# A change to a kernel

A Trainium2 kernel in raw Bass. Each change is traced through the code before it is run; then its result is given, and at the end why.

## The inputs

From the reference program:

~~~python
D_MODEL = 2048
BATCH = 1
SEQ = 256
DEPTH = 1
HEAD_DIM = 64
N_HEADS_SWA = 16
N_KV_SWA = 2
N_HEADS_FOX = 16
WINDOW = 128
BLOCK = 128
D_FF = 5632
CONV_WIDTH = 3
EPS = 1e-6
D_SWA = N_HEADS_SWA * HEAD_DIM
D_KV_SWA = N_KV_SWA * HEAD_DIM
D_FOX = N_HEADS_FOX * HEAD_DIM
D_MIX = D_SWA + D_FOX
D_IN = D_SWA + 2 * D_KV_SWA + 3 * D_FOX + N_HEADS_FOX
CTX_LEN = 256
GRID_W = 64
N_Q_HEADS = D_MODEL // (2 * HEAD_DIM)
N_KV_HEADS = N_Q_HEADS // 4
ATTN_WIDTH = N_Q_HEADS * HEAD_DIM
KV_WIDTH = N_KV_HEADS * HEAD_DIM
POOL_WINDOWS = (2, 4, 8, 16)
POOL_GROUPS = len(POOL_WINDOWS)
POOL_WIDTH = D_MODEL - ATTN_WIDTH
POOL_GROUP_DIM = POOL_WIDTH // POOL_GROUPS
MIX_WIDTH = ATTN_WIDTH + POOL_WIDTH
IN_WIDTH = ATTN_WIDTH + 2 * KV_WIDTH + POOL_WIDTH
D_FF_2 = 4 * D_MODEL
ROPE_BASE = 10000.0
N_MOD = 6
NEG_INF = -1e30
_drawn_inputs = setup_inputs
def setup_inputs(seed=0):
    out = dict(first_inputs(seed))
    for name, value in second_inputs(seed + 1).items():
        if name != "x":
            out[name + "_2"] = value
    return out
def setup_inputs(seed=0):
    import zlib
    import numpy as np
    out = dict(_drawn_inputs(seed))
    spreads = {}
    factors = {'conv_b': 3.515,
     'ctx_2': 6.005,
     'norm_attn_w_2': 8.0,
     'norm_mlp_w_2': 8.0,
     'b_ada_2': 2.928,
     'attn_sink_2': 8.0,
     'pool_scale_2': 4.858,
     'final_norm_w_2': 2.91}
    for name, (base, spread) in spreads.items():
        noise = np.random.default_rng([zlib.crc32(name.encode()), seed]).standard_normal(out[name].shape)
        drawn = base * np.exp(spread * noise) if base else spread * noise
        out[name] = __import__('jax').numpy.asarray(drawn.astype(out[name].dtype))
    for name, factor in factors.items():
        out[name] = (out[name] * factor).astype(out[name].dtype)
    return out
~~~

## The kernel

This version passes the check below. Parts that the changes do not touch are left out, as marked.

~~~python
from contextlib import ExitStack
import numpy as np
import concourse.bass as bass
from concourse import mybir
F32 = mybir.dt.float32
F32R = mybir.dt.float32r
ALU = mybir.AluOpType
ACT = mybir.ActivationFunctionType
AX_X = mybir.AxisListType.X
P = 128
TOK = 256
NB = TOK // P
D = 2048
KT = D // P
# ... lines 15 to 17 left out
N = 512
CK = N // P
LOADK = 4
STEPK = 2
# ... lines 22 to 25 left out
GV = N // 2
CT1 = FF1 // P
CTS = 2 * CT1
UPS1 = (8, 8, 6)
W_IN2 = 2560
Q2, K2, V2, U2 = 0, 1024, 1280, 1536
KV2 = 4
FF2 = 8192
GROUPS2 = 4
WINDOWS = (2, 4, 8, 16)
PG = 256
# ... lines 37 to 42 stand in the diff
NEG = -1e30
C_ID, C_QS, C_TRI, C_ONE, C_ALI, C_CAU, C_MASK, C_COS, C_SIN, C_END = 0, 128, 136, 264, 392, 776, 1160, 2184, 2312, 2440
SLOPES = 2.0 ** (-8.0 * np.arange(1, HEADS + 1) / HEADS)
PV = DH + 1
BIG = 3e38
PHASES = [("in1", 9, 4), ("out1", 4, 4), ("up1a", 8, 4), ("down1a", 4, 4), ("up1b", 8, 4), ("down1b", 4, 4),
          ("up1c", 6, 4), ("down1c", 4, 3), ("in2", 5, 4), ("out2", 4, 4), ("mlp2", 32, 4)]
FIRST_LOAD, FIRST_EVAC = {}, {}
# ... lines 51 to 58 left out
def constants():
# ... lines 60 to 72 left out
    for b in range(NB):
        q = b * P + p
        t[:, C_MASK + b * N:C_MASK + b * N + TOK] = np.where(np.abs(q - c) <= 128, 0.0, NEG)
        for rc, pos in enumerate((q // 64, q % 64)):
            ang = (pos.astype(np.float32) * freq[None, :]).astype(np.float32)
            for half in range(2):
                at = b * DH + rc * 32 + half * 16
                t[:, C_COS + at:C_COS + at + 16] = np.cos(ang)
                t[:, C_SIN + at:C_SIN + at + 16] = np.sin(ang) * (-1.0 if half == 0 else 1.0)
# ... lines 82 to 87 left out
def build(nc, a):
# ... lines 89 to 120 left out
    h_hi = place("h_hi", [P, KT, TOK], "h", dt=F32R)
    h_lo = place("h_lo", [P, KT, TOK], "h", 16 * KB_, F32R)
    a_hi = place("a_hi", [P, KT, TOK], "act", dt=F32R)
    a_lo = place("a_lo", [P, KT, TOK], "act", 16 * KB_, F32R)
# ... lines 125 to 168 left out
    ident, qscale = consts[:, 0:P], consts[:, P:P + 8]
# ... lines 170 to 172 left out
    premix = small("premix", [P, KT])
    convw = small("convw", [P, 4, CTS])
    bada = small("bada", [P, 96])
    adac = small("adac", [P, 8, KT])
    silu = small("silu", [P, 2, KT])
    comb = small("comb", [P, KT])
    combc = small("combc", [P, KT])
    ones_col = small("ones_col", [P, 1])
    ones_again = small("ones_again", [P, 1])
# ... lines 182 to 203 left out
    G = ctx.enter_context(nc.psum_tensor("G", [P, 4, N], F32))
    T = ctx.enter_context(nc.psum_tensor("T", [P, 4, N], F32))
    def sem(name):
        return ctx.enter_context(nc.semaphore(name))
    x_in = [sem(f"x_in{g}") for g in range(4)]
    pre_in, pre_turned, pre_ready, pre_hi = sem("pre_in"), sem("pre_turned"), sem("pre_ready"), sem("pre_hi")
    table_in, vec_in, vec2_in, misc_in = sem("table_in"), sem("vec_in"), sem("vec2_in"), sem("misc_in")
    raw_full = [sem(f"raw_full{i}") for i in range(8)]
    hi_ready, lo_ready, step_done = sem("hi_ready"), sem("lo_ready"), sem("step_done")
    bank_evac = sem("bank_evac")
    turned, up_read = sem("turned"), sem("up_read")
    base_ready, tap1, gelu_done, conv_used, a_first, a_ready = (
        sem("base_ready"), sem("tap1"), sem("gelu_done"), sem("conv_used"), sem("a_first"), sem("a_ready"))
    vec_turned, vec2_turned, cols_ready, cols2_ready, silu_e = (
        sem("vec_turned"), sem("vec2_turned"), sem("cols_ready"), sem("cols2_ready"), sem("silu_e"))
# ... lines 219 to 224 stand in the diff
    x_new, crossed, block_done = sem("x_new"), sem("crossed"), sem("block_done")
    vchain = sem("vchain")
    row_full, x_again, ctx_in, tab1_in, tab2_in, pool_in, final_in = (
        sem("row_full"), sem("x_again"), sem("ctx_in"), sem("tab1_in"), sem("tab2_in"), sem("pool_in"), sem("final_in"))
    y_zero, v_ones, va_ready, vb_ready, v2_ready = (
        sem("y_zero"), sem("v_ones"), sem("va_ready"), sem("vb_ready"), sem("v2_ready"))
    z_ready, e_ready, e1_ready, l_ready, lf_ready, c_done, c_ready = (
        sem("z_ready"), sem("e_ready"), sem("e1_ready"), sem("l_ready"), sem("lf_ready"), sem("c_done"), sem("c_ready"))
    qk_turned, qk_act, qk_dve = sem("qk_turned"), sem("qk_act"), sem("qk_dve")
    s_ready, es_in, masked, es_ready, p_ready, pt_turned, pt_act, pt_dve, pt_used, o_evac = (
        sem("s_ready"), sem("es_in"), sem("masked"), sem("es_ready"), sem("p_ready"), sem("pt_turned"),
        sem("pt_act"), sem("pt_dve"), sem("pt_used"), sem("o_evac"))
    dup_ready, rope_done, pooled_mm, pooled_ev = (
        sem("dup_ready"), sem("rope_done"), sem("pooled_mm"), sem("pooled_ev"))
    g_turned, g_copied, g_stored = sem("g_turned"), sem("g_copied"), sem("g_stored")
    out_ready, out_act, out_stored = sem("out_ready"), sem("out_act"), sem("out_stored")
    row_summed, row_added = sem("row_summed"), sem("row_added")
# ... lines 242 to 260 left out
    def bank(q):
        return T[:, q % 4, :]
# ... lines 263 to 268 left out
    def accs(q):
        if q == ADA_RUNS[ADA_LAST][0]:
            return [ada_acc5[:]]
        return [ada_third[:] if i == 2 else ada_acc[:, i] for i in ADA_ORDER[q][1]]
# ... lines 273 to 275 left out
    NARROW = 7
    def qk1(t, n=1):
        return qk1a[:, t:t + n, :] if t < 12 else qk1b[:, t - 12:t - 12 + n, :]
    def tt(pair):
        return T[:, 2 * pair:2 * pair + 2, :].rearrange("p a (j n) -> p (a j) n", n=TOK)
    block = ctx.enter_context(nc.Block())
    @block.sync
    def _(sp):
        def x_piece(g):
            sp.dma_start(x[:, :, g * N:g * N + N], tokens(a["x"])[:, :, g * N:g * N + N]).then_inc(x_in[g], 16)
        def load(l, src, d=0):
            for half in range(2):
                s = 2 * l + half
                if s >= 8:
                    sp.wait_ge(lo_ready, s - 7 + 2 * d)
                for k in range(2):
                    if len(src.shape) == 4:
                        dst, part = raw[:, s % 8, :, GV * k:GV * k + GV], src[:, STEPK * half:STEPK * half + STEPK, k, :]
                    else:
                        dst, part = raw[:, s % 8, k, 0:src.shape[2]], src[:, STEPK * half + k, :]
                    sp.dma_start(dst, part).then_inc(raw_full[s % 8], 16)
        def chunk(l, w, col, d=0, width=N, t0=0, loads=4):
            for k in range(loads):
                load(l + k, w[:, bass.ds(t0 + LOADK * k, LOADK), bass.ds(col, width)], d)
# ... lines 300 to 330 left out
        for k, col in enumerate((0, N, K2, U2, U2 + N)):
            chunk(l0 + 4 * k, w_in2, col)
# ... lines 333 to 336 left out
        with sp.Fori(0, GROUPS2) as g:
            for c in range(4):
                chunk(l0 + 4 * c, w_up2, g * (4 * N) + c * N, g * 32)
            for c in range(4):
                for k in range(4):
                    load(l0 + 16 + 4 * c + k,
                         w_down2[:, bass.ds(g * KT + LOADK * k, LOADK), c * N:c * N + N], g * 32)
        for b in range(NB):
            for half in range(2):
                cols = slice(half * 1024, half * 1024 + 1024)
                sp.wait_ge(out_ready, 2 * b + half + 1)
                sp.wait_ge(out_act, 2 * b + half + 1)
# ... lines 349 to 351 left out
    def _(pool):
# ... lines 353 to 369 left out
        def ada(run):
            q, first, count = ADA_RUNS[run]
            part, n = ADA_ORDER[q][0], ADA_BASE[run]
            def tile(t, half, wait):
                if wait is not None:
                    pool.wait_ge(ada_used, wait)
                pool.dma_start(ada_tiles(run)[:, half, :],
                               w_ada[:, bass.ds(t + first // 2, 1), part * D + half * ADA_HALF:part * D + (half + 1) * ADA_HALF]
                               .rearrange("p a n -> p (a n)")).then_inc(ada_full[half], 16)
# ... lines 379 to 399 left out
        pool.wait_ge(o_evac, 16)
        pool.wait_ge(squared, SQUARED["out1b"])
        load_row(a["post_mix_g"])
        pool.wait_ge(prep_turned, PREP["out1"] + UNITS)
        pool.dma_start(x[:], tokens(a["x"])).then_inc(x_again, 16)
        ada(2)
        ada(3)
        pool.wait_ge(x_new, X_NEW["up1"] + UNITS)
# ... lines 408 to 417 stand in the diff
        pool.wait_ge(h_ready, PREP["ctx"] + UNITS)
        pool.dma_start(tab2[:], a["table"][:, C_MASK:C_END]).then_inc(tab2_in, 16)
        pool.wait_ge(bank_evac, FIRST_EVAC["in2"] + 6)
        pool.memset(vx2[:], 1.0).then_inc(v_ones, 1)
        pool.wait_ge(bank_evac, FIRST_EVAC["out2"])
        pool.dma_start(pool_a[:], a["pool_table"].rearrange("p b (g t) -> p b g t", g=4)).then_inc(pool_in, 16)
        pool.dma_start(pool_w[:], a["pool_w_2"][0].rearrange("g (c p) d -> p g c d", p=P)).then_inc(pool_in, 16)
        pool.wait_ge(g_stored, 16)
# ... lines 426 to 436 left out
    def _(act):
        act.dma_start(consts[:], a["table"][:, C_ID:C_TRI]).then_inc(table_in, 16)
        act.dma_start(stage[0:KT, 6, :], a["pre_mix_g"][0].rearrange("(t p) -> t p", p=P)).then_inc(pre_in, 16)
# ... lines 440 to 451 left out
        def sqrt_table():
            act.activation(unused[:], ones_col[:], ACT.Sqrt)
# ... lines 454 to 458 left out
        def high(name, q, gain, hi, k0=0):
            act.wait_ge(prep_turned, PREP[name] + q + 1)
            if gain is None:
                ins = act.activation(pair_of(hi, q), bank(q), ACT.Copy)
            else:
                for j in range(2):
                    k = 2 * q + j
                    ins = act.activation(hi[:, k, :], bank(q)[:, TOK * j:TOK * j + TOK], ACT.Copy,
                                         scale=gain[:, k - k0:k - k0 + 1])
# ... lines 468 to 479 left out
        def hi(s, d=0, width=N):
# ... lines 481 to 483 left out
            act.activation(w_hi[:, s % 4, :, 0:width], raw[:, s % 8, :, 0:width],
# ... lines 485 to 489 left out
        def body(s, d=0, post=None, n=8):
            his(s + 3, 3, d)
            if post:
                post[0]()
            his(s + 6, 1, d)
            if post:
                post[1]()
            his(s + 7, n - 4, d)
        def evac(dst, parity, func=ACT.Copy, width=N, s=None, d=0, scaled=False):
            act.wait_ge(step_done, s + d)
            for b in range(NB):
                scale = rstdx[:, b:b + 1] if scaled else 1.0
                act.activation(dst(b), G[:, 2 * parity + b, 0:width], func, scale=scale).then_inc(bank_evac, 1)
        act.wait_ge(table_in, 16)
        act.activation(unused[:], ident[:, 0:1], ACT.Exp)
        act.wait_ge(pre_ready, 1)
        s0 = 2 * FIRST_LOAD["in1"]
# ... lines 507 to 534 left out
        s0 = 2 * FIRST_LOAD["in1"]
        def in1_evac(n):
            width = W_IN1 - 8 * N if n == NARROW else N
# ... lines 538 to 595 left out
        for j in range(HEADS):
# ... lines 597 to 599 left out
            act.activation(pt1[:, 2 * j % 4, :], T[:, 0, 0:3 * P], ACT.Copy).then_inc(pt_act, 1)
# ... lines 601 to 608 left out
        s0 = 2 * FIRST_LOAD["out1"]
# ... lines 610 to 673 left out
        def post1(u, tile, du=0, dt=0):
            def taps():
                act.wait_ge(turned, u + 1 + du)
                if u >= 1:
                    act.wait_ge(conv_used, u + du)
# ... lines 679 to 683 left out
            def gelu():
                act.wait_ge(up_read, u + 1 + du)
# ... lines 686 to 727 left out
        for g, n in zip("abc", UPS1):
            s0, u0 = 2 * FIRST_LOAD["up1" + g], UP0["up1" + g]
# ... lines 730 to 746 left out
            s0, per = 2 * FIRST_LOAD["down1" + g], 8 if n == 8 else 6
# ... lines 748 to 769 left out
        s0 = 2 * FIRST_LOAD["in2"]
# ... lines 771 to 777 left out
        for k, col in enumerate((0, N, K2, U2, U2 + N)):
# ... lines 779 to 812 left out
        for j in range(HEADS):
            for i in range(2):
# ... lines 815 to 818 left out
                act.activation(pt2[:, u % 4, :], T[:, i, :], ACT.Copy).then_inc(pt_act, 1)
            if j + 2 < HEADS:
                exps2(j + 2)
        for g in range(4):
            act.wait_ge(pooled_mm, g + 1)
            act.activation(pooled[:, 2 * g:2 * g + 2, :], G[:, g, :].rearrange("p (a n) -> p a n", a=2),
                           ACT.Copy).then_inc(pooled_ev, 1)
        s0 = 2 * FIRST_LOAD["out2"]
# ... lines 827 to 831 left out
        for c in range(4):
            if c == 0:
                his(s0 + 7, 4)
            else:
                if c == 3:
                    sqrt_table()
                body(s0 + 8 * c, n=7 if c == 3 else 8)
# ... lines 839 to 843 left out
        begin(2 * FIRST_LOAD["mlp2"], lambda q: high_shifted("up2", q, comb, adac[:, 3, :], h_hi))
        s0, u0 = 2 * FIRST_LOAD["mlp2"], UP0["mlp2"]
        def post2(u, du):
            def square():
                act.wait_ge(turned, u + 1 + du)
                act.wait_ge(a_ready, u + du)
                act.activation(conv[:], tt(0), ACT.Square).then_inc(up_read, 1)
            return square, lambda: None
        def group2(s, u, d, du, begun=False, last=False):
            for c in range(4):
                if c == 0 and begun:
                    his(s + 8, 3)
                else:
                    body(s + 8 * c, d, post2(u + c - 1, du) if c else None)
                up_evac(c, s + 8 * c + 8, d, ACT.Relu)
            for c in range(4):
                body(s + 32 + 8 * c, d, None if c else post2(u + 3, du))
                if last and c:
                    new_squares("final")(c - 1)
        group2(s0, u0, 0, 0, begun=True)
        with act.Fori(0, GROUPS2 - 2) as g:
            group2(s0 + 64, u0 + 4, g * 64, g * 4)
        group2(s0 + 64 * (GROUPS2 - 1), u0 + 4 * (GROUPS2 - 1), 0, 0, last=True)
# ... lines 867 to 876 left out
    def _(dve):
        chain = [0]
        def link(ins):
            chain[0] += 1
            ins.then_inc(vchain, 1)
            dve.wait_ge(vchain, chain[0])
        def lo(s, d=0, width=N):
# ... lines 884 to 886 left out
            dve.tensor_tensor(w_lo[:, s % 4, :, 0:width], raw[:, s % 8, :, 0:width],
                              w_hi[:, s % 4, :, 0:width].bitcast(F32), ALU.subtract).then_inc(lo_ready, 1)
# ... lines 889 to 891 left out
        def ada_op(run, k, d=0, dt=0):
            q, first, _ = ADA_RUNS[run]
            half, n = k % 2, ADA_BASE[run] + k
            dve.wait_ge(ada_full[half], 16 * (n // 2 + 1) + dt * 16)
            if n:
                dve.wait_ge(ada_used, n + d)
            for c, acc in enumerate(accs(q)):
                if first + k < 2 and run != ADA_LAST:
                    ins = dve.tensor_scalar(acc[:, half, :], ada_w[:, half, :], silu[:, c, 0:1], None, ALU.mult)
                else:
                    ins = dve.scalar_tensor_tensor(out=acc[:, half, :], in0=ada_tiles(run)[:, half, :],
                                                   scalar=silu[:, c, bass.ds(dt + (first + k) // 2, 1)],
                                                   in1=acc[:, half, :], op0=ALU.mult, op1=ALU.add)
            ins.then_inc(ada_used, 1)
        def first_finish(c):
            dve.wait_ge(ada_summed, c + 1)
            src = G[:, 3, 0:KT] if c else T[:, 3, 0:KT]
            dve.tensor_tensor(adac[:, 6 * c, :], src, bada[:, 0:KT], ALU.add).then_inc(first_read, 1)
            if c:
# ... lines 911 to 924 stand in the diff
            raw_sums = ssq[:, cols] if keep is None else keep
            link(dve.tensor_reduce(raw_sums, sums[:, :, parts], AX_X, ALU.add))
            dve.tensor_scalar(ssq[:, cols], raw_sums, 1.0 / width, EPS, ALU.mult, ALU.add).then_inc(mean_ready, 1)
            if meanwhile is not None:
                meanwhile()
            dve.wait_ge(root_ready, k + 1)
            dve.reciprocal(dst, ssq[:, 4 + at:4 + at + NB]).then_inc(rstd_ready, 1)
            dve.wait_ge(rstd_ready, k + 1)
# ... lines 933 to 939 left out
        def low(name, q, gain, hi, lo_out, k0=0):
            dve.wait_ge(prep_hi, PREP[name] + q + 1)
            if gain is None:
                ins = dve.tensor_tensor(pair_of(lo_out, q), bank(q), pair_of(hi, q).bitcast(F32), ALU.subtract)
            else:
                for j in range(2):
                    k = 2 * q + j
                    ins = dve.scalar_tensor_tensor(out=lo_out[:, k, :], in0=bank(q)[:, TOK * j:TOK * j + TOK],
                                                   scalar=gain[:, k - k0:k - k0 + 1], in1=hi[:, k, :].bitcast(F32),
# ... lines 949 to 953 left out
        dve.memset(ones_col[:], 1.0)
        dve.wait_ge(pre_turned, 1)
        dve.tensor_copy(premix[:], G[:, 3, 0:KT]).then_inc(pre_ready, 1)
        dve.wait_ge(pre_ready, 1)
        s0 = 2 * FIRST_LOAD["in1"]
        def first_low(q):
            low("in1", q, premix, h_hi, h_lo)
        def silu_columns():
# ... lines 962 to 964 left out
            link(dve.tensor_scalar(flat, flat, 1.0, None, ALU.add))
            link(dve.reciprocal(flat, flat))
            link(dve.tensor_tensor(flat, flat, gains[:, 0:32], ALU.mult))
        def in1_tile(k):
            half = k % 2
            dve.wait_ge(ada_full[half], 16 * (k // 2 + 1))
            for c in range(2):
                ins = dve.scalar_tensor_tensor(out=ada_acc[:, c, half, :], in0=ada_w[:, half, :],
                                               scalar=silu[:, c, k // 2:k // 2 + 1],
                                               in1=ada_acc[:, c, half, :], op0=ALU.mult, op1=ALU.add)
            ins.then_inc(ada_used, 1)
            dve.wait_ge(ada_used, k + 1)
# ... lines 977 to 981 left out
        dve.tensor_copy(gains[:], G[:, 3, P:P + 120]).then_inc(cols_ready, 1)
# ... lines 983 to 997 left out
        def first_vectors():
            dve.wait_ge(vec2_turned, 1)
            dve.tensor_copy(convw[:].rearrange("p a b -> p (a b)"), T[:, 1, 0:4 * CTS])
            dve.tensor_copy(bada[:], T[:, 2, 0:96]).then_inc(cols2_ready, 1)
# ... lines 1002 to 1006 left out
            dve.tensor_tensor(select[:], ident[:, 0:HEADS], ident[:, 32:32 + HEADS], ALU.add)
        def forget():
            dve.wait_ge(bank_evac, 2 * NARROW + 2)
            for b in range(NB):
                ins = dve.tensor_tensor(ct8[:, b, :], p1[:, b, FB:FB + HEADS], bforget[:], ALU.add)
# ... lines 1012 to 1015 left out
        def forget_exp():
            dve.wait_ge(e_ready, 1)
            dve.tensor_scalar(lf[:], lf[:], 1.0, None, ALU.add).then_inc(e1_ready, 1)
# ... lines 1019 to 1022 left out
        def forget_rows():
# ... lines 1024 to 1029 left out
            for c0, n in ((0, P), (P, TOK)):
                ins = dve.scalar_tensor_tensor(out=cT[32:48, c0:c0 + n], in0=T[32:48, 3, 0:n], scalar=-1 / SCALE,
# ... lines 1032 to 1052 left out
        def sinks(j, heads, sink):
            dve.wait_ge(masked, heads)
            dve.tensor_tensor(es[:, j % 4, :].rearrange("p (i k) -> p i k", k=NB),
                              nm[:, j % 4, :].rearrange("p (i k) -> p i k", k=NB),
                              sink.unsqueeze(2).broadcast_to([P, 2, NB]), ALU.add).then_inc(es_in, 1)
# ... lines 1058 to 1090 left out
        for j in range(HEADS):
# ... lines 1092 to 1094 left out
            dve.tensor_copy(pt1[:, (2 * j + 1) % 4, :], T[:, 1, 0:3 * P]).then_inc(pt_dve, 1)
# ... lines 1096 to 1110 left out
        s0 = 2 * FIRST_LOAD["out1"]
# ... lines 1112 to 1124 left out
        def weighed(c, b):
            dve.tensor_tensor(y[:, b, c * N:c * N + N], G[:, 2 * (c % 2) + b, :], row[:, c * N:c * N + N],
# ... lines 1127 to 1145 left out
        def residual(q, z=None):
            cols = slice(q * UCOLS, q * UCOLS + UCOLS)
            for b in range(NB):
                src = y[:, b, cols] if z is None else z(b)
                ins = dve.scalar_tensor_tensor(out=x[:, b, cols], in0=src, scalar=rstd[:, b:b + 1], in1=x[:, b, cols],
                                               op0=ALU.mult, op1=ALU.add)
            ins.then_inc(x_new, 1)
        def begin(s, rows, low):
# ... lines 1154 to 1165 left out
            rows(7)
            low(4)
            lo(s + 3)
            low(5)
            lo(s + 4)
            low(6)
            lo(s + 5)
            low(7)
# ... lines 1174 to 1183 stand in the diff
                    post[1]()
                elif not post or k >= 4:
                    left = n - k if not post else n - max(k, 4)
                    for _ in range(-(-len(adas) // left)):
                        ada_op(*adas.pop(0))
        def post1(u, tile, a_tile, du=0, dt=0):
            def taps():
                dve.wait_ge(base_ready, u + 1 + du)
                for tap in (1, 0):
                    k = 2 - tap
                    for j in range(CK):
                        t = (tile + j) if j < 2 else (CT1 + tile + j - 2)
                        ins = dve.scalar_tensor_tensor(out=conv[:, j, k:TOK], in0=tt(0)[:, j, 0:TOK - k],
                                                       scalar=convw[:, tap, bass.ds(t + dt, 1)], in1=conv[:, j, k:TOK],
                                                       op0=ALU.mult, op1=ALU.add)
                    if tap:
                        ins.then_inc(tap1, 1)
                        dve.wait_ge(tap1, u + 1 + du)
                ins.then_inc(up_read, 1)
            def product():
                hi, lo_ = (t[:, bass.ds(a_tile + dt, 2), :] for t in (a_hi, a_lo))
                dve.wait_ge(gelu_done, u + 1 + du)
                dve.tensor_tensor(prod[:], conv[:, 0:2, :], conv[:, 2:4, :], ALU.mult).then_inc(conv_used, 1)
                dve.wait_ge(conv_used, u + 1 + du)
                dve.tensor_copy(hi, prod[:]).then_inc(a_first, 1)
                dve.wait_ge(a_first, u + 1 + du)
                dve.tensor_tensor(lo_, prod[:], hi.bitcast(F32), ALU.subtract).then_inc(a_ready, 1)
            return taps, product
        def down_evac(c, e, d=0):
            dve.wait_ge(step_done, e + d)
            for b in range(NB):
                dve.tensor_tensor(y[:, b, c * N:c * N + N], y[:, b, c * N:c * N + N], G[:, 2 * (c % 2) + b, :],
                                  ALU.add).then_inc(bank_evac, 1)
# ... lines 1217 to 1226 left out
        def cross(c, b, z):
            link(dve.tensor_tensor_reduce(out=conv[:, 0:2, :].rearrange("p a b -> p (a b)"), in0=z, in1=x[:, b, c * N:c * N + N],
                                          scale=2.0, scalar=0.0, op0=ALU.mult, op1=ALU.add,
                                          accum_out=dots[:, 1, b, c:c + 1]))
        def down_body(s, c):
# ... lines 1232 to 1238 left out
            elif c == 2:
# ... lines 1240 to 1242 left out
                dve.tensor_copy(grow[:], T[0:16, 3, 0:P]).then_inc(g_copied, 1)
# ... lines 1244 to 1247 left out
                los(s + 4, 2)
                times_row(2)
                lo(s + 6)
                for q in range(UNITS):
                    ctx_scale(q)
                lo(s + 7)
        ctx_scale = scale_rows(cx, cx, lambda q, b: rstdc[:, b:b + 1])
        def combine(dst, norm, part):
# ... lines 1256 to 1269 stand in the diff
                dve.wait_ge(y_zero, 1)
            if n == 8:
                with dve.Fori(0, n - 1) as i:
                    body(s0 + 8, i * 8, post1(u0, tile, 0, i, i * 2),
                         adas=[(run_up, first + k, i * each, i * (each // 2)) for k in range(each)])
            else:
                for c in range(1, n):
                    body(s0 + 8 * c, 0, post1(u0 + c - 1, tile + 2 * c - 2, 2 * c - 2),
                         adas=[(run_up, first + each * (c - 1) + k) for k in range(each)])
            tile += 2 * n
            s0, per = 2 * FIRST_LOAD["down1" + g], 8 if n == 8 else 6
            for c in range(4):
                if n == 6 and c:
# ... lines 1283 to 1293 stand in the diff
            else:
                dve.wait_ge(step_done, 2 * FIRST_LOAD["in2"])
            dve.tensor_tensor(y[:, b, 3 * N:4 * N], y[:, b, 3 * N:4 * N], G[:, 2 + b, :], ALU.add).then_inc(bank_evac, 1)
            dve.wait_ge(bank_evac, FIRST_EVAC["in2"] - NB + b + 1)
            dve.tensor_tensor(u_buf[:, b, :], y[:, b, 3 * N:4 * N], row[:, 3 * N:4 * N], ALU.mult).then_inc(crossed, 1)
            dve.wait_ge(crossed, 3 + b + 1)
            cross(3, b, u_buf[:, b, :])
        root("y2", rstd[:, 0:NB])
        dve.wait_ge(squared, SQUARED["in2"])
        r = rstd[:, 0:NB]
        link(dve.tensor_reduce(sums[:], dots[:].rearrange("p k b c -> p (k b) c"), AX_X, ALU.add))
        for more in (sums[:, NB:2 * NB], xx[:]):
            for b in range(NB):
                ins = dve.scalar_tensor_tensor(out=sums[:, b:b + 1], in0=sums[:, b:b + 1], scalar=r[:, b:b + 1],
                                               in1=more[:, b:b + 1], op0=ALU.mult, op1=ALU.add)
            link(ins)
# ... lines 1310 to 1321 left out
        def rotate(b, first, heads, done):
            cols = slice(DH * first, DH * (first + heads))
# ... lines 1324 to 1326 left out
            for s in range(2):
                ins = dve.tensor_tensor(rot5[:, :, :, s, :], qk5[:, :, :, 1 - s, :],
                                        sin[:, b, :, s, :].unsqueeze(1).broadcast_to([P, heads, 2, 16]), ALU.mult)
            link(ins)
            link(dve.tensor_tensor(qk, qk, cos[:, b, :].unsqueeze(1).broadcast_to([P, heads, DH]), ALU.mult))
            dve.tensor_tensor(qk, qk, rot[:, 0:heads, :], ALU.add).then_inc(rope_done, 1)
# ... lines 1333 to 1337 left out
        s0 = 2 * FIRST_LOAD["in2"]
# ... lines 1339 to 1358 left out
        def masks2(j):
            t, k = j // 2, j % 2
            dve.wait_ge(s_ready, HEADS + j + 1)
            for i in range(2):
# ... lines 1363 to 1366 left out
                dve.tensor_tensor_reduce(out=sm2[:, u % 4, :], in0=G[:, u % 4, :], in1=tab2[:, MASK2 + N * k:MASK2 + N * k + N],
                                         scale=-SCALE, scalar=nsink[:, 1, h:h + 1], op0=ALU.add, op1=ALU.min,
# ... lines 1369 to 1381 left out
        s0 = 2 * FIRST_LOAD["out2"]
# ... lines 1383 to 1387 left out
        for c in range(4):
# ... lines 1389 to 1394 left out
            if c < 3:
# ... lines 1396 to 1399 left out
                dve.tensor_tensor(x[:, :, cols], x[:, :, cols], y[:, :, cols], ALU.add).then_inc(x_new, 1)
            else:
                combine(comb, NORM_M, 4)
                for b in range(NB):
# ... lines 1404 to 1409 left out
                    dve.tensor_tensor(x[:, b, cols], x[:, b, cols], y[:, b, cols], ALU.add).then_inc(x_new, 1)
# ... lines 1411 to 1413 left out
        def post2(u, c, du):
            def split():
                dve.wait_ge(up_read, u + 1 + du)
                dve.tensor_copy(a_hi[:, 4 * c:4 * c + 4, :], conv[:]).then_inc(a_first, 1)
                dve.wait_ge(a_first, u + 1 + du)
# ... lines 1419 to 1421 left out
        def group2(s, u, d, du, first=0, dk=0, dt=0, begun=False, last=False):
            for c in range(4):
                body(s + 8 * c, d, post2(u + c - 1, c - 1, du) if c else None,
                     adas=[(ADA_LAST, first + 2 * c + k, dk, dt) for k in range(2)], k0=5 if begun and c == 0 else 0)
            if begun:
                dve.wait_ge(y_zero, 3)
            for c in range(4):
                body(s + 32 + 8 * c, d, None if c else post2(u + 3, 3, du))
# ... lines 1430 to 1439 left out
                else:
                    gated(c)
                    for b in range(NB):
# ... lines 1443 to 1448 left out
                        dve.tensor_tensor(x[:, b, cols], x[:, b, cols], y[:, b, cols], ALU.add).then_inc(x_new, 1)
                        dve.wait_ge(x_new, X_NEW["final"] + 3 + b + 1)
                        weighed_out(cols, slice(b, b + 1))
        def gated(c):
            cols = slice(c * N, c * N + N)
            link(dve.tensor_tensor(y[:, :, cols], y[:, :, cols], row[:, cols].unsqueeze(1).broadcast_to([P, NB, N]), ALU.mult))
            ins = dve.tensor_tensor(x[:, :, cols], x[:, :, cols], y[:, :, cols], ALU.add)
# ... lines 1456 to 1458 left out
            else:
                link(ins)
# ... lines 1461 to 1466 left out
        def g_row(half):
            dve.wait_ge(row_full, 64)
            dve.wait_ge(row_summed, half + 1)
            for c in (2 * half, 2 * half + 1):
                ins = dve.tensor_tensor(row[:, c * N:c * N + N], row[:, c * N:c * N + N], T[:, 2 + c % 2, :], ALU.add)
            ins.then_inc(row_added, 1)
            dve.wait_ge(row_added, half + 1)
        s0, u0 = 2 * FIRST_LOAD["mlp2"], UP0["mlp2"]
        dve.wait_ge(y_zero, 2)
        group2(s0, u0, 0, 0, begun=True)
        with dve.Fori(0, GROUPS2 - 2) as g:
            group2(s0 + 64, u0 + 4, g * 64, g * 4, 8, g * 8, g * 4)
        group2(s0 + 64 * (GROUPS2 - 1), u0 + 4 * (GROUPS2 - 1), 0, 0, 8 * (GROUPS2 - 1), last=True)
# ... lines 1480 to 1485 left out
    def _(pe):
        def step(s, parity, acts, kt, first, last, ready=None, d=0, width=N):
            pe.wait_ge(hi_ready, s + 1 + d)
            pe.wait_ge(lo_ready, s + 1 + d)
            if ready is not None:
                pe.wait_ge(*ready)
            for j in range(STEPK):
                wh, wl = w_hi[:, s % 4, j, 0:width], w_lo[:, s % 4, j, 0:width]
                for n, (hi, lo) in enumerate(acts):
                    for b in range(NB):
                        out = G[:, 2 * (parity if n == 0 else 1) + b, 0:width]
                        ah, al = hi[:, kt + j, b * P:b * P + P], lo[:, kt + j, b * P:b * P + P]
                        f, l = first and j == 0, last and j == STEPK - 1
                        pe.matmul(out, ah, wh, start=f, stop=False)
# ... lines 1500 to 1509 stand in the diff
        H, A = [(h_hi, h_lo)], [(a_hi, a_lo)]
        def turn(name, src, q):
            if name in NORMED:
                if name != "up2":
                    pe.wait_ge(xn_act, NORMED[name] + q + 1)
                pe.wait_ge(xn_dve, NORMED[name] + q + 1)
            if name == "up1":
# ... lines 1517 to 1521 left out
            for j in range(2):
                for b in range(NB):
                    mm = pe.transpose(bank(q)[:, TOK * j + b * P:TOK * j + b * P + P],
                                      src[:, b, (2 * q + j) * P:(2 * q + j + 1) * P], ident)
            mm.then_inc(prep_turned, 1)
        def turns(name, src, first=0, last=UNITS):
            for q in range(first, last):
                turn(name, src, q)
        def begin(name, src, s, parity, ready):
            turns(name, src, 0, 3)
            steps(s, 0, 1, parity, H, ready)
            turns(name, src, 3, 5)
            steps(s, 1, 2, parity, H, ready)
            turns(name, src, 5, 7)
            steps(s, 2, 3, parity, H, ready)
            turns(name, src, 7, 8)
        def last_steps(s, acts, kt, ready):
            for k in range(2):
                pe.wait_ge(hi_ready, s + k + 1)
                pe.wait_ge(lo_ready, s + k + 1)
                pe.wait_ge(*ready(kt // STEPK + k))
            for b in range(NB):
                for k in range(2):
                    for j in range(STEPK):
                        wh, wl = w_hi[:, (s + k) % 4, j, :], w_lo[:, (s + k) % 4, j, :]
                        hi, lo = acts
                        ah, al = (t[:, kt + STEPK * k + j, b * P:b * P + P] for t in (hi, lo))
                        last = k == 1 and j == STEPK - 1
                        pe.matmul(G[:, 2 + b, :], ah, wh, start=False, stop=False)
                        pe.matmul(G[:, 2 + b, :], ah, wl, start=False, stop=False)
                        mm = pe.matmul(G[:, 2 + b, :], al, wh, start=False, stop=last)
                    if b == 1:
# ... lines 1554 to 1574 stand in the diff
        pe.wait_ge(table_in, 16)
        keep_busy(2)
        turns("in1", x, 0, 1)
        pe.wait_ge(pre_in, 16)
        pe.transpose(G[:, 3, 0:KT], stage[0:KT, 6, :], ident[0:KT, 0:KT]).then_inc(pre_turned, 1)
        turns("in1", x, 1, 4)
        pe.wait_ge(pre_ready, 1)
        pe.wait_ge(vec_in, 16 * 9)
        pe.transpose(G[:, 3, P:P + 120], stage[0:120, 0, :], ident[0:120, 0:120]).then_inc(vec_turned, 1)
        keep_busy(6)
        s0, r = 2 * FIRST_LOAD["in1"], prepped("in1")
        steps(s0, 0, 2, 0, H, r)
        turns("in1", x, 4, 6)
        steps(s0, 2, 3, 0, H, r)
        turns("in1", x, 6, 8)
        steps(s0, 3, 8, 0, H, r)
# ... lines 1591 to 1593 left out
        def turn1_qk(g):
# ... lines 1595 to 1601 left out
            for j, col in enumerate(QK[4 * g:4 * g + 4]):
                for b in range(NB):
                    src = p1[:, b, col:col + P] if col >= 0 else dup1[:, b, -1 - col].rearrange("p a d -> p (a d)")
                    mm = pe.transpose(tt(g % 2)[:, j, b * P:b * P + P], src, ident)
            mm.then_inc(qk_turned, 1)
        def in1_steps(n, k0, k1):
            steps(s0 + 8 * n, k0, k1, n % 2, H, r, 2 * (n - 1), width=W_IN1 - 8 * N if n == NARROW else N)
        in1_steps(1, 0, 3)
        pe.wait_ge(vec2_in, 16 * 5)
        for k in range(4):
            pe.transpose(T[:, 1, k * CTS:(k + 1) * CTS], stage[0:CTS, 1 + k, :], ident[0:CTS, 0:CTS])
        pe.transpose(T[:, 2, 0:96], stage[0:96, 5, :], ident[0:96, 0:96]).then_inc(vec2_turned, 1)
# ... lines 1614 to 1618 left out
        def scores1(j):
# ... lines 1620 to 1625 left out
            if j >= 8:
                for n in (2 * j, 2 * j + 1):
                    h = n - HEADS
                    pe.matmul(G[:, (n + 2) % 4, 0:3 * P], select[:, h:h + 1].broadcast_to([P, P]), cT[:], start=True, stop=False)
            for blk, (c0, w) in enumerate(((0, P), (P, 2 * P))):
                for i in range(2):
# ... lines 1632 to 1635 left out
                    mm = pe.matmul(G[:, (n + 2) % 4, c0:c0 + w], qk1(q)[rows, 0, P * blk:P * blk + P], qk1(k)[rows, 0, 0:w],
                                   start=j < 8, stop=j < 8 or blk == NB - 1)
            mm.then_inc(s_ready, 1)
# ... lines 1639 to 1644 left out
        pe.matmul(T[0:48, 3, 0:TOK], lf48[:, 0, :], tab1[:, TRI:TRI + TOK], start=True, stop=False)
        pe.matmul(T[0:48, 3, P:TOK], lf48[:, 1, :], tab1[:, TRI:TRI + P], start=False, stop=True).then_inc(c_done, 1)
# ... lines 1647 to 1650 left out
        def turn_p(n, src, width):
            pe.wait_ge(p_ready, n + 1)
            for c in range(width // P):
                mm = pe.transpose(T[:, n % 2, P * c:P * c + P], src[:, P * c:P * c + P], ident)
            mm.then_inc(pt_turned, 1)
# ... lines 1656 to 1661 left out
        def pv1(j):
# ... lines 1663 to 1672 left out
            for i in range(2):
                n = 2 * j + i
                v = n // 8 if n < HEADS else 2 + n - HEADS
                out = T[:, 2 + j % 2, 2 * PV * i:2 * PV * i + 2 * PV]
# ... lines 1677 to 1705 left out
        s0, e0, r = 2 * FIRST_LOAD["out1"], FIRST_EVAC["out1"], prepped("out1")
        steps(s0, 0, 1, 0, H, r)
        turns("out1", o1, 4, 6)
        steps(s0, 1, 2, 0, H, r)
        turns("out1", o1, 6, 8)
        steps(s0, 2, 8, 0, H, r)
        pe.wait_ge(ada_col, 1)
        steps(s0 + 8, 0, 8, 1, H, r)
        steps(s0 + 16, 0, 8, 0, H, r, e0 + 2)
        steps(s0 + 24, 0, 6, 1, H, r, e0 + 4)
        last_steps(s0 + 30, H[0], 12, r)
        def turn_up(u, e, d=0, du=0, de=0):
            pe.wait_ge(bank_evac, e + de)
            if u >= 1:
                pe.wait_ge(up_read, u + du)
            for j in range(CK):
# ... lines 1722 to 1760 stand in the diff
        begin("in2", y, s0, 0, r)
        steps(s0, 3, 8, 0, H, r)
        for q in range(UNITS):
            turn("ctx", cx, q)
            step(s0 + 8 + q, 1, H, STEPK * q, q == 0, q == 7, None)
        pe.wait_ge(bank_evac, e0 + 4)
        for k in range(8):
            step(s0 + 16 + k, 0, H + A, STEPK * k, k == 0, k == 7, (h_ready, PREP["ctx"] + k + 1))
        def turn_qk(g):
# ... lines 1770 to 1772 left out
            for j in range(4):
                for b in range(NB):
# ... lines 1775 to 1780 left out
                    mm = pe.transpose(out, src, ident)
            mm.then_inc(qk_turned, 1)
        steps(s0 + 24, 0, 8, 0, H, r, e0 + 6)
# ... lines 1784 to 1786 left out
        steps(s0 + 32, 0, 4, 1, H, r, e0 + 8)
# ... lines 1788 to 1790 left out
        steps(s0 + 32, 4, 8, 1, H, r)
        pe.wait_ge(bank_evac, e0 + 10)
# ... lines 1793 to 1795 left out
        def scores2(j):
# ... lines 1797 to 1801 left out
            for i in range(2):
                rows = slice(DH * i, DH * i + DH)
                mm = pe.matmul(G[:, (2 * j + i) % 4, :], q2t[rows, t, P * blk:P * blk + P], k2t[rows, t // 2, :],
                               start=True, stop=True)
            mm.then_inc(s_ready, 1)
# ... lines 1807 to 1812 left out
        def pv2(j):
# ... lines 1814 to 1816 left out
            for i in range(2):
# ... lines 1818 to 1820 left out
                for c in range(4):
                    mm = pe.matmul(T[:, 2 + t % 2, at_:at_ + PV], pt2[:, u % 4, P * c:P * c + P], vx2[:, c, t // 2, :],
                                   start=c == 0, stop=c == 3)
                mm.then_inc(pt_used, 1)
# ... lines 1825 to 1827 left out
        for g in range(4):
            for c in range(2):
                for b in range(NB):
                    mm = pe.matmul(G[:, g, TOK * c:TOK * c + TOK], p2[:, b, U2 + PG * g + P * c:U2 + PG * g + P * c + P],
                                   pool_a[:, b, g, :], start=b == 0, stop=b == NB - 1)
            mm.then_inc(pooled_mm, 1)
# ... lines 1834 to 1836 left out
        def mix(q):
            g = q - 4
            pe.wait_ge(h_ready, PREP["out2"] + q - 3)
            for dt in range(2):
                for c in range(2):
                    mm = pe.matmul(bank(q)[:, TOK * dt:TOK * dt + TOK], pool_w[:, g, c, P * dt:P * dt + P], pooled[:, 2 * g + c, :],
                                   start=c == 0, stop=c == 1)
            mm.then_inc(prep_turned, 1)
        s0, e0, r = 2 * FIRST_LOAD["out2"], FIRST_EVAC["out2"], prepped("out2")
# ... lines 1846 to 1854 left out
        def row_sum(half):
            pe.wait_ge(ada_used, ADA_END[ADA_RUNS[ADA_LAST][0]])
            if half:
                pe.wait_ge(row_added, half)
            for c in range(2):
                mm = pe.matmul(T[:, 2 + c, :], ones_col[:].broadcast_to([P, P]), ada_acc5[:, half, c * N:c * N + N],
                               start=True, stop=True)
            mm.then_inc(row_summed, 1)
        s0, e0, u0, r = 2 * FIRST_LOAD["mlp2"], FIRST_EVAC["mlp2"], UP0["mlp2"], prepped("up2")
        def group2(s, e, u, d=0, de=0, du=0, begun=2, last=False):
            def ready(k):
# ... lines 1866 to 1882 left out
        group2(s0, e0, u0, begun=3)
# ... lines 1884 to 1905 left out
~~~

## The check

Each version is built for the chip and then run in the instruction-level simulator with its race detector on. The run must end, and the outputs must be finite and agree with the reference within bounds. A version can fail by a data race, a semaphore race, a deadlock, NaN or inf, wrong values, a read of memory that it has not written, or a refusal by the build. The simulator fills memory that was never written with NaN and refuses most reads of bytes that still belong to an earlier tile. The race detector takes semaphore waits and drains, with what follows from them, as order. Queue order serves between TensorE's matmuls and transposes, except in the row-tile case below; on another engine it does not order a compute instruction's write after an earlier compute instruction's read, whatever the distance. It also counts as data races, when nothing orders them, two engines on one PSUM bank and 32-partition quadrant, reads included; two matmuls from different row tiles of one tiling mode into one bank and quadrant; and two Pool instructions in which different Q7 cores both read or both write the same 16 partitions, the cores being counted from each operand's start partition. A wait on an engine's compute instruction covers its earlier compute instructions. Most reads of SBUF or PSUM bytes last written under another tensor's name are refused, padding included.

## Change 1, to the kernel above

~~~diff
--- before.py
+++ after.py
@@ -37,6 +37,7 @@
 ADA_HALF = 1024
 ADA_ORDER = ((0, (0, 1)), (3, (2,)), (1, (0, 1)), (4, (2,)), (2, (0,)), (5, (0,)))
 ADA_RUNS = ((0, 0, 32), (2, 0, 2), (2, 2, 12), (1, 0, 2), (1, 2, 30), (2, 14, 16), (2, 30, 2), (3, 0, 32), (4, 0, 16), (4, 16, 16), (5, 0, 32))
+ADA_SUMS = ((1, 0), (2, 0), (2, 1), (3, 0), (4, 0))
 ADA_LAST = len(ADA_RUNS) - 1
 ADA_BASE = [sum(r[2] for r in ADA_RUNS[:n]) for n in range(len(ADA_RUNS))]
 ADA_END = [max(b + r[2] for b, r in zip(ADA_BASE, ADA_RUNS) if r[0] == q) for q in range(len(ADA_ORDER))]
@@ -219,6 +220,7 @@
     ada_full = [sem("ada_full0"), sem("ada_full1")]
     ada_used, ada_summed, ada_col, ada_zero, first_read = (
         sem("ada_used"), sem("ada_summed"), sem("ada_col"), sem("ada_zero"), sem("first_read"))
+    ada_turned, ada_folded = sem("ada_turned"), sem("ada_folded")
     squared, mean_ready, root_ready, rstd_ready = sem("squared"), sem("mean_ready"), sem("root_ready"), sem("rstd_ready")
     xn_act, xn_dve, prep_turned, tmp_act, tmp_dve, prep_hi, h_ready = (
         sem("xn_act"), sem("xn_dve"), sem("prep_turned"), sem("tmp_act"), sem("tmp_dve"), sem("prep_hi"), sem("h_ready"))
@@ -408,10 +410,10 @@
         pool.memset(y[:], 0.0).then_inc(y_zero, 1)
         for run in range(4, 9):
             ada(run)
-        pool.wait_ge(ada_col, 4)
+        pool.wait_ge(ada_col, 5)
         load_row(a["post_ffn_g"])
         ada(9)
-        pool.wait_ge(ada_col, 5)
+        pool.wait_ge(ada_col, 6)
         pool.dma_start(cx, tokens(a["ctx_2"])).then_inc(ctx_in, 16)
         pool.wait_ge(g_copied, 1)
         pool.dma_start(ada_rows.rearrange("r (t p) -> t (r p)", p=P), grow[:]).then_inc(g_stored, 16)
@@ -911,14 +913,17 @@
                 dve.memset(ones_again[:], 1.0).then_inc(ada_col, 1)
                 dve.wait_ge(ada_col, 1)
                 dve.wait_ge(first_read, 2)
-        def ada_finish(q):
-            dve.wait_ge(ada_summed, q + 2)
-            part, bufs = ADA_ORDER[q]
-            dve.tensor_tensor(adac[:, part, :], T[:, 3, 0:KT], bada[:, KT * part:KT * part + KT], ALU.add)
-            if len(bufs) == 2:
-                dve.tensor_tensor(adac[:, 6 + part, :], T[:, 3, KT:2 * KT], bada[:, KT * part:KT * part + KT], ALU.add)
-            dve.memset(ones_again[:], 1.0).then_inc(ada_col, 1)
-            dve.wait_ge(ada_col, q + 1)
+        def ada_fold(v, half):
+            q, c = ADA_SUMS[v]
+            part = ADA_ORDER[q][0]
+            col = adac[:, part + 6 * c, 8 * half:8 * half + 8]
+            dve.wait_ge(ada_turned, 2 * v + half + 1)
+            dve.tensor_reduce(col, T[:, 2:4, :].rearrange("p a (t n) -> p (a t) n", n=P), AX_X, ALU.add).then_inc(ada_folded, 1)
+            if half:
+                dve.wait_ge(ada_folded, 2 * v + 2)
+                link(dve.tensor_tensor(adac[:, part + 6 * c, :], adac[:, part + 6 * c, :], bada[:, KT * part:KT * part + KT], ALU.add))
+                dve.memset(ones_again[:], 1.0).then_inc(ada_col, 1)
+                dve.wait_ge(ada_col, v + 2)
         def root(name, dst, width=D, at=0, parts=slice(0, 4), keep=None, sums=sq, meanwhile=None):
             k, cols = STAT[name], slice(at, at + NB)
             dve.wait_ge(squared, SQUARED[name])
@@ -1174,10 +1179,12 @@
             lo(s + 6)
             lo(s + 7)
         begin(2 * FIRST_LOAD["up1a"], residual, lambda q: low("up1", q, gains[:, PRE_FFN:], h_hi, h_lo))
-        def body(s, d=0, post=None, n=8, adas=(), k0=0):
+        def body(s, d=0, post=None, n=8, adas=(), k0=0, fold=None):
             adas = list(adas)
             for k in range(k0, n):
                 lo(s + 3 + k, d)
+                if fold is not None and k in (3, 5):
+                    ada_fold(fold, k // 5)
                 if post and k == 2:
                     post[0]()
                 elif post and k == 3:
@@ -1256,14 +1263,12 @@
             link(dve.tensor_scalar(dst[:], adac[:, part, :], 1.0, None, ALU.add))
             link(dve.tensor_tensor(dst[:], dst[:], gains[:, norm:norm + KT], ALU.mult))
         tile = 0
-        for g, n, run_up, run_down, fin_up, fin_down in (("a", 8, 4, 5, None, 1), ("b", 8, 7, 8, 2, 3),
-                                                         ("c", 6, 9, None, None, 4)):
+        for g, n, run_up, run_down, fold_up, fold_down in (("a", 8, 4, 5, None, {1: 0}), ("b", 8, 7, 8, 1, {1: 2, 2: 3}),
+                                                           ("c", 6, 9, None, None, {0: 4})):
             s0, u0 = 2 * FIRST_LOAD["up1" + g], UP0["up1" + g]
             first, each = {"a": (2, 4), "b": (4, 4), "c": (1, 3)}[g]
             begun = {"a": [(3, 0), (3, 1)], "b": [(6, 0), (6, 1)], "c": []}[g]
-            body(s0, adas=begun + [(run_up, k) for k in range(first)], k0=5 if g == "a" else 0)
-            if fin_up is not None:
-                ada_finish(fin_up)
+            body(s0, adas=begun + [(run_up, k) for k in range(first)], k0=5 if g == "a" else 0, fold=fold_up)
             if g == "a":
                 root("up1", rstdx[:], keep=xx[:])
                 link(dve.tensor_scalar(xx[:], xx[:], D * EPS, None, ALU.add))
@@ -1283,11 +1288,9 @@
                     down_body(s0 + per * c, c)
                 else:
                     body(s0 + per * c, 0, post1(u0 + n - 1, tile - 2, 2 * n - 2) if c == 0 else None, per,
-                         adas=[(run_down, 4 * c + k) for k in range(4)] if run_down is not None else ())
+                         adas=[(run_down, 4 * c + k) for k in range(4)] if run_down is not None else (), fold=fold_down.get(c))
                 if n == 8 or c < 3:
                     down_evac(c, s0 + per * c + per)
-                if c == 0 and fin_down is not None:
-                    ada_finish(fin_down)
         for b in range(NB):
             if b == 0:
                 dve.wait_ge(block_done, 2)
@@ -1500,10 +1503,12 @@
                         pe.matmul(out, ah, wl, start=False, stop=False)
                         mm = pe.matmul(out, al, wh, start=False, stop=l)
             mm.then_inc(step_done, 1)
-        def steps(s, k0, k1, parity, acts, ready, e=None, d=0, de=0, per=8, width=N):
+        def steps(s, k0, k1, parity, acts, ready, e=None, d=0, de=0, per=8, width=N, fold=None):
             if k0 == 0 and e is not None and not (isinstance(e, int) and e <= 0):
                 pe.wait_ge(bank_evac, e + de)
             for k in range(k0, k1):
+                if fold is not None and k in (3, 5):
+                    ada_turn(fold, k // 5)
                 step(s + k, parity, acts, STEPK * k, k == 0, k == per - 1, ready(k), d, width)
         def prepped(name):
             return lambda k: (h_ready, PREP[name] + k + 1)
@@ -1554,21 +1559,22 @@
                         mm.then_inc(step_done, 1)
                 if b == 0:
                     mm.then_inc(block_done, 1)
-        def ada_part(q, c, out):
-            for t in range(KT):
-                mm = pe.matmul(out[:, t:t + 1], accs(q)[c][:, t // 8, (t % 8) * P:(t % 8 + 1) * P],
-                               ones_col[:], start=True, stop=True)
-            if q == 0 or c == len(accs(q)) - 1:
-                mm.then_inc(ada_summed, 1)
-        def ada_sum(q):
-            pe.wait_ge(ada_used, ADA_END[q])
-            if q >= 1:
-                pe.wait_ge(ada_col, q)
-            for c in range(len(accs(q))):
-                ada_part(q, c, T[:, 3, KT * c:KT * c + KT])
+        def ada_turn(v, half):
+            q, c = ADA_SUMS[v]
+            if half == 0:
+                pe.wait_ge(ada_used, ADA_END[q])
+                pe.wait_ge(ada_col, v + 1)
+            else:
+                pe.wait_ge(ada_folded, 2 * v + 1)
+            for t in range(8):
+                mm = pe.transpose(T[:, 2 + t // 4, (t % 4) * P:(t % 4 + 1) * P], accs(q)[c][:, half, t * P:t * P + P], ident)
+            mm.then_inc(ada_turned, 1)
         def first_sum(c):
             pe.wait_ge(ada_used, ADA_END[0])
-            ada_part(0, c, G[:, 3, 0:KT] if c else T[:, 3, 0:KT])
+            out = G[:, 3, 0:KT] if c else T[:, 3, 0:KT]
+            for t in range(KT):
+                mm = pe.matmul(out[:, t:t + 1], accs(0)[c][:, t // 8, (t % 8) * P:(t % 8 + 1) * P], ones_col[:], start=True, stop=True)
+            mm.then_inc(ada_summed, 1)
         def keep_busy(n):
             for _ in range(n):
                 pe.transpose(G[:, 2, 0:P], ident, ident)
@@ -1722,39 +1728,36 @@
                 for b in range(NB):
                     mm = pe.transpose(tt(0)[:, j, b * P:b * P + P], u_buf[:, b, P * j:P * j + P], ident)
             mm.then_inc(turned, 1)
-        for g, n, fin_up, fin_down in (("a", 8, None, 1), ("b", 8, 2, 3), ("c", 6, None, 4)):
+        for g, n, fold_up, fold_down in (("a", 8, None, {1: 0}), ("b", 8, 1, {1: 2, 2: 3}), ("c", 6, None, {0: 4})):
             s0, e0, u0, r = 2 * FIRST_LOAD["up1" + g], FIRST_EVAC["up1" + g], UP0["up1" + g], prepped("up1")
             sd, ed = 2 * FIRST_LOAD["down1" + g], FIRST_EVAC["down1" + g]
             per = 8 if n == 8 else 6
             def ready(k, u0=u0):
                 return a_ready, u0 + k + 1
-            def up_pair(s, e, u, d, de, du, tail=False, finish=None, begun=2):
+            def up_pair(s, e, u, d, de, du, tail=False, fold=None, begun=2):
                 for c in range(2):
-                    steps(s + 8 * c, 2 if c else begun, 8, c, H, r, d=d)
+                    steps(s + 8 * c, 2 if c else begun, 8, c, H, r, d=d, fold=None if c else fold)
                     if tail and c == 1:
                         steps(sd, 0, 2, 0, A, ready, ed - 2, per=per)
                     else:
                         steps(s + 8 * c + 8, 0, 2, 1 - c, H, r, e + 2 * c, d, de)
                     turn_up(u + c, e + 2 * c + 2, d, du, de)
-                    if c == 0 and finish is not None:
-                        ada_sum(finish)
             if g == "a":
                 begin("up1", x, s0, 0, r)
-                up_pair(s0, e0, u0, 0, 0, 0, finish=fin_up, begun=3)
+                up_pair(s0, e0, u0, 0, 0, 0, fold=fold_up, begun=3)
             else:
                 steps(s0, 0, 2, 0, H, r, e0 - 2)
-                up_pair(s0, e0, u0, 0, 0, 0, finish=fin_up)
+                up_pair(s0, e0, u0, 0, 0, 0, fold=fold_up)
             with pe.Fori(0, n // 2 - 2) as i:
                 up_pair(s0 + 16, e0 + 4, u0 + 2, i * 16, i * 4, i * 2)
             up_pair(s0 + 8 * n - 16, e0 + 2 * n - 4, u0 + n - 2, 0, 0, 0, tail=True)
             for c in range(4):
-                steps(sd + per * c, 2 if c == 0 else 0, 4 if n == 6 and c == 3 else per, c % 2, A, ready, ed + 2 * (c - 1), per=per)
+                steps(sd + per * c, 2 if c == 0 else 0, 4 if n == 6 and c == 3 else per, c % 2, A, ready, ed + 2 * (c - 1), per=per,
+                      fold=fold_down.get(c))
                 if n == 6 and c == 3:
                     last_steps(sd + 22, A[0], 8, ready)
-                if c == 0 and fin_down is not None:
-                    ada_sum(fin_down)
                 if c == 1 and g == "c":
-                    pe.wait_ge(ada_col, 5)
+                    pe.wait_ge(ada_col, 6)
                     pe.transpose(T[0:KT, 3, 0:P], adac[:, 2, :], ident).then_inc(g_turned, 1)
         pe.wait_ge(g_copied, 1)
         s0, e0, r = 2 * FIRST_LOAD["in2"], FIRST_EVAC["in2"], prepped("in2")
~~~

### Trace

1. Inventory, in diff order.
- `ADA_SUMS = ((1, 0), (2, 0), (2, 1), (3, 0), (4, 0))` is new, listing (q, accumulator) for v = 0..4.
- Two semaphores are new: `ada_turned` and `ada_folded`.
- The Pool waits on `ada_col` become 5 and 6 (were 4 and 5).
- DVE `ada_finish` becomes `ada_fold`: it reads T banks 2 and 3 and writes `adac`.
- DVE `body` gets `fold`, at k = 3 and k = 5.
- The DVE phase table gets up1b: 1; down1a: {1: 0}; down1b: {1: 2, 2: 3}; down1c: {0: 4}. Both old finish calls go.
- PE `steps` gets `fold`. `ada_part` and `ada_sum` become `ada_turn`, and `first_sum` is inlined.
- The PE phase table, `up_pair` and the down loop match, and the wait before `g_turned` becomes 6.

2. Run arithmetic. The run lengths 32, 2, 12, 2, 30, 16, 2, 32, 16, 16, 32 give bases 0, 32, 34, 46, 48, 78, 94, 96, 128, 144, 160. So `ADA_END` is 32, 78, 96, 128, 160, 192. The accumulators are q=1 `ada_third`, q=2 `ada_acc[:,0]` and `[:,1]`, q=3 `ada_third`, q=4 `ada_acc[:,0]`.

3. Do the sums address the right values? In `ada_turn`, t = 0..7 puts `accs(q)[c][:, half, t*128:...]` at T bank 2 + t//4, column (t%4)*128. For half 0, t=0 lands in bank 2 column 0, t=4 in bank 3 column 0, and t=7 in bank 3 column 384. After the transpose, the output partition is the feature within the block and the free index is the old partition. `"p a (t n) -> p (a t) n"` gives [128, 8, 128], and the X reduction sums the old partitions into [128, 8]. The target is `8*half:8*half+8`, the same column that t//8 and t%8 gave before. Output parts: v=0 → 3, v=1 → 1, v=2 → 7, v=3 → 4, v=4 → 2, all inside 8 slots. The bias slice follows `part`, as before. Values agree.

4. Are the operands legal? Each transpose takes 128x128 from SBUF, with the F32 `ident`, into a 512-byte piece of one F32 bank. The accumulators' declaration is left out. The old code multiplied them by `ones_col` on PE, so their layout and PE use are already established. The reduction has one PSUM input and an SBUF output, which the Trainium skill's PSUM page allows VectorE. The added `tensor_tensor` is all SBUF.

5. `ada_col` values. `first_finish` leaves 1. Fold v raises it to v + 2 and waits for `v + 2`; PE turn v waits for `v + 1`. The sequence is 2, 3, 4, 5, 6. Old q=3 gave 4 and is now v=3 giving 5, so Pool's `wait_ge(ada_col, 5)` keeps its meaning. Old q=4 gave 5 and is now v=4 giving 6, so the `cx` load and the PE wait for 6 also keep theirs. The out1 wait for 1 is untouched.

6. Does each half get its own turn? v=0: turned 1 and 2, folded 1 and 2. v=2: DVE waits 5 then 6, and PE half 1 waits `ada_folded` 5. v=4: 9 and 10, folded 9. Call order on both engines is 0, 1, 2, 3, 4. All folds lie outside `Fori`: the looped `body` and `up_pair` pass none. `k // 5` gives 0 at 3 and 1 at 5.

7. Can up1b deadlock? DVE `body(s0)` has six adas and no post. k=0 takes (6,0), k=1 takes (6,1), k=2 takes (7,0). So `ada_used` has passed 96 before the fold at k=3. PE has `begun=2`, runs k=2, then `ada_turn(1, 0)` before step s0+3. DVE has issued `lo(s0+6)`. Its slot is s%4, so it needs step s0+2, which PE queued before the turn. Before the k=5 fold DVE issues `lo(s0+7)` and `lo(s0+8)`, whose slots need steps s0+3 and s0+4, both ahead of PE's second turn. That turn needs folded 3, given at DVE k=3. No cycle.

8. Down1a c=1. PE first waits `bank_evac` ed, evacuations from the up phase. `ada_used` 78 is reached by first 2 plus 4*7 of run 4 in up1a. Steps 0 to 2 precede the turn, with the slot arithmetic of step 7. For down1b c=2, PE waits ed+2, which is `down_evac(0)`, already executed by DVE before body 1. Run 7 ends at 4 + 28 = 32, so 128 is reached before down1b.

9. Down1c c=0, the one fold beside a post. PE had steps 0 and 1 in the tail, runs step 2, then `ada_turn(4, 0)`. `ada_used` 160 comes from 1 + 3*5 = 16 of run 9 during up1c. DVE at k=2 does taps, at k=3 the fold, then `product`. Step 5 needs `a_ready` u0+6, which `product` posts. Does anything PE does before the first turn need that product? Step 2 needs u0+3, an earlier unit. The second turn precedes step 5 and needs only folded 9. per=6 still includes k=5. It proceeds.

10. Can Pool starve a fold? Run 9's tiles now wait for `ada_col` 5, at down1b c=2, k=5. Between there and up1c DVE uses only run 8 tiles, loaded in `range(4, 9)` before that wait. Run 9 is first taken in up1c, after the fold. Pool's `cx` follows v=4, ahead of the down1c c=2 work.

11. Are accumulators overwritten before they are turned? v=0 reads `ada_third` in down1a, and q=3 first rewrites it at (7,0) in up1b, after DVE waited for turned 2. v=1 reads `ada_acc[:,0]` in up1b, and run 8 restarts it in down1b. v=2 reads `ada_acc[:,1]` in down1b c=1, while run 8 is active. `accs(4)` contains only index 0, so `[:,1]` stays untouched. v=3 and v=4 have no later writer before the Pool waits in step 5. Each DVE write follows a wait on `ada_turned`.

12. T banks 2 and 3. The up/down turns use `tt(0)`, banks 0 and 1, as do taps and squares. The up1 preparation used all four banks, but PE's k=7 step waits for all eight `h_ready`, so its readers precede v=0. PE half 1 waits for the reduction of half 0, and the next v waits for `ada_col`, posted after the half 1 reduction. `T[0:KT, 3, 0:P]` follows `wait_ge(ada_col, 6)`. No pair shares a bank unordered in the printed lines. The ACT down-phase code is left out.

13. DVE neighbours. The bias add waits `ada_folded` 2v+2, so both halves have landed. `link` orders the add itself, and its wait is on `vchain`. The repeated `ones_again` memsets are separated by the `ada_col` wait. `combine` reads part 4 in out2, long after v=3.

14. Removed names. `ada_summed` now receives two increments, and `first_finish` waits c + 1 = 1 and 2. The printed calls to `ada_sum` and `ada_finish` are all replaced. Omitted lines might hold another, but every q from 1 to 4 is accounted for and q=5 uses `row_sum`.

15. Weighing. No fault follows from the printed code. The riskiest new access is PE's read of `ada_acc[:,1]` in down1b beside run 8, closed by `ADA_ORDER[4]` naming only accumulator 0. Next is PE's rewrite of T banks 2 and 3 for half 1, closed by `pe.wait_ge(ada_folded, 2 * v + 1)`. The remaining doubt is in omitted ACT and placement lines. The forecast is a pass.

Verdict before the run: it passes the check (chance of passing: 88 in 100).

### Result

The version passed the check. It also gave the right result on a Trainium2 chip.

## Why change 1 passed

A near version deadlocked:

~~~text
DeadlockException: Deadlock detected!
simulate(): machine quiescent with 12 timeline(s) still parked — deadlock:
  Core 0: DVE waits for PE, PE waits for DVE.
  The program has branches, so an instruction said to be still to come may never run.
  Core 0: DVE is stuck at I-7484 (TensorReduce, kernel.py:921): ada_turned (Sem144) is 8 and must be >= 9. PE I-14145 (Matmult, kernel.py:1570) would add 1, but comes 8 instructions after I-14137, where PE is stuck; 1 more instruction would add to it.
[cut]
~~~

From that version to this one:

~~~diff
--- before.py
+++ after.py
@@ -1184,6 +1184,6 @@
             for k in range(k0, n):
                 lo(s + 3 + k, d)
-                if fold is not None and k in (4, 6):
-                    ada_fold(fold, k // 6)
+                if fold is not None and k in (3, 5):
+                    ada_fold(fold, k // 5)
                 if post and k == 2:
                     post[0]()
@@ -1265,5 +1265,5 @@
         tile = 0
         for g, n, run_up, run_down, fold_up, fold_down in (("a", 8, 4, 5, None, {1: 0}), ("b", 8, 7, 8, 1, {1: 2, 2: 3}),
-                                                           ("c", 6, 9, None, 4, {})):
+                                                           ("c", 6, 9, None, None, {0: 4})):
             s0, u0 = 2 * FIRST_LOAD["up1" + g], UP0["up1" + g]
             first, each = {"a": (2, 4), "b": (4, 4), "c": (1, 3)}[g]
@@ -1508,6 +1508,6 @@
                 pe.wait_ge(bank_evac, e + de)
             for k in range(k0, k1):
-                if fold is not None and k in (4, 6):
-                    ada_turn(fold, k // 6)
+                if fold is not None and k in (3, 5):
+                    ada_turn(fold, k // 5)
                 step(s + k, parity, acts, STEPK * k, k == 0, k == per - 1, ready(k), d, width)
         def prepped(name):
@@ -1729,5 +1729,5 @@
                     mm = pe.transpose(tt(0)[:, j, b * P:b * P + P], u_buf[:, b, P * j:P * j + P], ident)
             mm.then_inc(turned, 1)
-        for g, n, fold_up, fold_down in (("a", 8, None, {1: 0}), ("b", 8, 1, {1: 2, 2: 3}), ("c", 6, 4, {})):
+        for g, n, fold_up, fold_down in (("a", 8, None, {1: 0}), ("b", 8, 1, {1: 2, 2: 3}), ("c", 6, None, {0: 4})):
             s0, e0, u0, r = 2 * FIRST_LOAD["up1" + g], FIRST_EVAC["up1" + g], UP0["up1" + g], prepped("up1")
             sd, ed = 2 * FIRST_LOAD["down1" + g], FIRST_EVAC["down1" + g]
~~~

The easiest place to break is v=4. `ada_turn(4, 0)` waits `ada_used` for `ADA_END[4]`, which is 144 + 16 = 160, and DVE itself must make those increments. Here `{0: 4}` puts the fold in down1c c=0. By then up1c has done 1 + 3*5 = 16 tiles of run 9, so 160 is reached.

The near version had `("c", 6, 9, None, 4, {})`, which folds in up1c's first body. Only one run 9 tile, (9, 0), precedes the fold there, so `ada_used` is 145. DVE then stops at `dve.wait_ge(ada_turned, 2 * v + half + 1)`, the message's "is 8 and must be >= 9", and the other 15 tiles sit behind it. PE stops 8 instructions before the incrementing transpose, ahead of the turn's eight transposes. The message does not name its wait; likely it is `pe.wait_ge(ada_used, ADA_END[q])`, since `ada_col` was already 5 after v=3.

The change of k to `(3, 5)` belongs to the same move: down1c bodies have `per` 6, so k=6 would never occur and half 1 would be skipped. That mix is not run.

The deciding rule comes from the code: a DVE wait must not precede, in its own queue, the increments that PE needs to release it. The message fits it: it shows DVE and PE each waiting for the other, without printing the semaphore on which PE waits.

The trace in hindsight. Step 9 decides it: it recounts 16 run 9 tiles before the fold, gets 160, and checks that `per` 6 still includes k=5. Steps 7 and 8 do the same for the other folds. Step 12 left the ACT down-phase code open, step 14 possible omitted calls, and step 4 inferred legality from the old PE use because the accumulators' declaration is left out. The pass settles these doubts for the simulator, and the reported chip run gave the right result too.

To carry over. When a change moves a cross-engine handshake into a loop body, count the producer's increments issued before its blocking wait against the consumer's threshold, and check that the shortest body still reaches every chosen k.
